# A change to a kernel

A Trainium2 kernel in raw Bass. Each change is traced through the code before it is run; then its result is given, and at the end why.

## The inputs

From the reference program:

~~~python
D_MODEL = 1024
BATCH = 1
SEQ = 256
DEPTH = 1
MIX_WIDTH = D_MODEL
POOL_WIDTH = MIX_WIDTH // 2
POOL_WINDOWS = (2, 4, 8, 16)
N_POOL_GROUPS = len(POOL_WINDOWS)
POOL_GROUP_WIDTH = POOL_WIDTH // N_POOL_GROUPS
ATTN_WIDTH = MIX_WIDTH - POOL_WIDTH
HEAD_DIM = 64
N_HEADS = ATTN_WIDTH // HEAD_DIM
IN_WIDTH = POOL_WIDTH + 3 * ATTN_WIDTH + N_HEADS
D_FF = 4 * D_MODEL
BLOCK_Q = 128
LN_EPS = 1e-5
NEG_INF = -1e30
ALPHA = float((2.0 * DEPTH) ** 0.25)
BETA = float((8.0 * DEPTH) ** -0.25)
DEPTH_2 = 2
N_MIXERS = 4
EPS = 1e-6
D_FF_2 = 2816
REL_BUCKETS = 32
REL_MAX_DIST = 2048
REL_HEADS = 8
A_HEADS = 8
A_HEAD_DIM = D_MODEL // A_HEADS
IDX_HEADS = 8
IDX_DIM = 64
TOPK_MAX = 256
Q_BLOCK = 128
A_SPLITS = (D_MODEL, 2 * D_MODEL, 3 * D_MODEL,
            3 * D_MODEL + IDX_HEADS * IDX_DIM,
            3 * D_MODEL + IDX_HEADS * IDX_DIM + IDX_DIM)
A_IN = 3 * D_MODEL + IDX_HEADS * IDX_DIM + IDX_DIM + IDX_HEADS
B_CHUNK = 128
B_HALF = 3 * D_MODEL
B_GROUPS = 8
def setup_inputs(seed=0):
    out = dict(first_inputs(seed))
    for name, value in second_inputs(seed + 1).items():
        if name != "x":
            out[name + "_2"] = value
    return out
def setup_inputs(seed=0):
    import zlib
    import numpy as np
    out = dict(_drawn_inputs(seed))
    spreads = {}
    factors = {'b_b_in_2': 3.995, 'b_ln_g_2': 3.398, 'b_ln_b_2': 8.0, 'b_b_sp_2': 3.303}
    for name, (base, spread) in spreads.items():
        noise = np.random.default_rng([zlib.crc32(name.encode()), seed]).standard_normal(out[name].shape)
        drawn = base * np.exp(spread * noise) if base else spread * noise
        out[name] = __import__('jax').numpy.asarray(drawn.astype(out[name].dtype))
    for name, factor in factors.items():
        out[name] = (out[name] * factor).astype(out[name].dtype)
    return out
~~~

## The kernel

This version passes the check below. Parts that the changes do not touch are left out, as marked.

~~~python
from collections import namedtuple
from contextlib import ExitStack
import numpy as np
import concourse.bass as bass
from concourse import mybir
F32 = mybir.dt.float32
F32R = mybir.dt.float32r
ACT = mybir.ActivationFunctionType
ALU = mybir.AluOpType
AX_X = mybir.AxisListType.X
P = 128
SEQ = 256
TT = SEQ // P
D = 1024
KD = D // P
N = 512
SLAB = 2048
RAW = 3
RING = 6
# ... lines 20 to 22 left out
HEADS = 8
# ... lines 24 to 33 left out
BUCKETS, MAX_DIST = 32, 2048
DISTS = 384
# ... lines 36 to 58 left out
    def upto(self, end):
        while self.next < min(end, self.total):
            self.one(self.next)
            self.next += 1
# ... lines 63 to 65 left out
Unit = namedtuple("Unit", "kind m i last to factor wait")
# ... lines 67 to 75 left out
def build(nc, dr):
    with ExitStack() as ctx:
# ... lines 78 to 83 left out
        def stage(name, signals, first=0, count=0):
            return namedtuple(name, "first end " + signals)(
                first, first + count, *[sem(f"{name}_{s}") for s in signals.split()])
        raw = sb("raw", [P, RAW, SLAB])
        whi = sb("whi", [P, RING, SLAB], F32R)
        wlo = sb("wlo", [P, RING, SLAB], F32R)
        vec = sb("vec", [P, VRING, VW])
        h = sb("h", [P, TT, D])
        xt = sb("xt", [P, 2, KD, SEQ], F32R)
        hid = sb("hid", [P, 2 * N])
        ht = sb("ht", [P, 2, 2, 4, SEQ], F32R)
        hlf = also("hlf", [P, 2, 1024], 4096)
# ... lines 96 to 102 left out
        acc = ctx.enter_context(nc.psum_tensor("acc", [P, 4, N], F32))
# ... lines 104 to 113 left out
        raw_loaded = [sem(f"raw_loaded{i}") for i in range(RAW)]
        vec_loaded = [sem(f"vec_loaded{i}") for i in range(VRING)]
        hi_done, lo_done, slab_used = sem("hi_done"), sem("lo_done"), sem("slab_used")
        const_loaded, half_set = sem("const_loaded"), sem("half_set")
        small_loaded, bands_loaded, h_loaded = sem("small_loaded"), sem("bands_loaded"), sem("h_loaded")
        x_hi, x_lo, piece_hi, piece_lo = sem("x_hi"), sem("x_lo"), sem("piece_hi"), sem("piece_lo")
        PIECES = [range(0, 1), range(1, 2), range(2, 4), range(4, 6), range(6, 8)]
        piece_loaded = [sem(f"piece_loaded{i}") for i in range(len(PIECES))]
# ... lines 122 to 129 left out
        PROJ = "unit_ready evac"
# ... lines 131 to 144 left out
        def slabs(n):
            at[0] += n
            return dict(first=at[0] - n, count=n)
        w_in = stage("w_in", PROJ, **slabs(8))
# ... lines 149 to 151 left out
        w_out = stage("w_out", "acc_ready", **slabs(4))
        l0 = stage("l0", LAYER)
        mlp = stage("mlp", "unit_ready crossed evac hid_ready hi_ready ht_ready acc_ready", **slabs(4 * (DFF1 // 512)))
        l1 = stage("l1", LAYER)
        ffa = stage("ffa", FUSED, **slabs(3 * (DFF2 // 256)))
        a_in = stage("a_in", PROJ, **slabs(15))
        idx = stage("idx", "rel_ready relu_ready rel_used wi_copied wi_turned")
        att2 = stage("att2", ATT)
        a_out = stage("a_out", "acc_ready", **slabs(4))
        ffb = stage("ffb", FUSED, **slabs(3 * (DFF2 // 256)))
        ffc = stage("ffc", FUSED, **slabs(3 * (DFF2 // 256)))
        b_in = stage("b_in", PROJ + " gelu_ready", **slabs(12))
        vln = stage("vln", LAYER + " done")
        mixb = stage("mixb", FUSED + " mix_ready", **slabs(4 * (HALF_B // 512)))
        ffd = stage("ffd", FUSED, **slabs(3 * (DFF2 // 256)))
        SLABS = at[0]
        f_mlp = fused_shape(mlp.first, mlp.end, DFF1 // 512, 4)
        f_mix = fused_shape(mixb.first, mixb.end, HALF_B // 512, 4)
        f_ffa, f_ffb, f_ffc, f_ffd = (fused_shape(s.first, s.end, DFF2 // 256, 2) for s in (ffa, ffb, ffc, ffd))
        n0, n1, n2, n3, n4, n5, n6, n7 = (norm_stage(i, order, end) for i, (order, end) in enumerate((
            (BY_TILE, f_mlp.start), (BY_TILE, f_ffa.start), (BY_HALF, ffa.end + RING), (BY_TILE, f_ffb.start),
            (BY_HALF, f_ffc.start), (BY_HALF, ffc.end + RING), (BY_HALF, f_ffd.start), (BY_TILE, 0))))
        pairs = (mm, tp)
        def unit_list(stg, parts):
            out, m, ready = [], stg.first, 0
            for kind, dest, step, factor in parts:
                for i in range(1 if kind == "wide" else 2):
                    last = kind == "wide" or i == 1
                    ready += not last
                    out.append(Unit(
                        kind=kind, m=m, i=i, last=last, to=None if dest is None else dest + i * step,
                        factor=factor,
                        wait=(slab_used, m + (1 if kind == "wide" else 2)) if last
                        else (stg.unit_ready, ready + (stg is w_in and m > stg.first))))
                m += 1 if kind == "wide" else 2
            assert m == stg.end
            return out
        IN_UNITS = unit_list(w_in, [("tokens", V1, N, None), ("turned", QT1, N, DH1 ** -0.5),
# ... lines 190 to 192 left out
        A_UNITS = unit_list(a_in, [("tokens", V2, D, None), ("wide", 0, 0, None), ("turned", None, 0, None),
                                   ("turned", QT2, N, None), ("turned", QT2 + D, N, None),
                                   ("turned", KT2, N, None), ("turned", KT2 + D, N, None),
                                   ("tokens", V2 + N, D, None)])
# ... lines 197 to 203 left out
        ptf, att = hlf[:, 0, :], hlf[:, 1, :]
        gate_raw = reg[:, U1:U1 + KD * GATE_W]
        gate_hi = ht[:, 1, 0, 0:2, :].rearrange("p q n -> p (q n)")[:, 0:KD * GATE_W]
        gate_w = gate_hi.rearrange("p (k n) -> p k n", k=KD)
# ... lines 208 to 220 left out
        def xn_tile(t):
            return hid[:, :] if t == 0 else reg[:, 0:D]
        def acc_done(eng, src, ready, last):
            if last:
                eng.wait_ge(slab_used, src.end)
# ... lines 226 to 232 left out
        def split_by(stg, f, c, i):
            if i == 1:
                return f.up[c + 1] + f.lead + 2 if c < f.chunks - 1 else stg.end + 4 - f.rows
# ... lines 236 to 238 left out
        def in_bank(stg, n):
            return (tp if stg is w_in and n in (Q_IN, Q_IN + 1) else mm)[:, n % 2, :]
        def unit_buf(c, i):
            return hid[:, i * N:(i + 1) * N]
        def pair_of(stg, i):
            return pairs[1 - i] if stg is mixb else pairs[i]
        def mixed_of(c, i):
# ... lines 246 to 270 stand in the diff
                load(m)
            for t in range(TT):
                for j in range(2):
                    if (t, j) == (1, 1):
                        sp.wait_ge(xn_ready_act, 1)
                    else:
                        sp.wait_ge(xn_ready, 2 * t + j + 1)
                    sp.dma_start(dr["out"][t * P:(t + 1) * P, j * N:(j + 1) * N],
                                 xn_tile(t)[:, j * N:(j + 1) * N]).then_inc(stored, 16)
            sp.wait_ge(stored, 16 * 2 * TT)
        @block.gpsimd
        def _(pq):
            def load_vec(v, free, count):
                if free is not None:
                    pq.wait_ge(free, count)
                src = dr["vectors"][v]
                pq.dma_start(vec[:, v % VRING, :],
# ... lines 288 to 290 left out
            def power(n, value, eps, t, ready, base=0, to=LRSTD):
                pq.wait_ge(ready, base + t + 1)
                steps[0] += 1
                nc.gpsimd.tensor_scalar(st[:, VAR + t:VAR + t + 1], st[:, value:value + 1], eps, None,
                                        ALU.add).then_inc(pool_step, 1)
                pq.wait_ge(pool_step, steps[0])
                nc.gpsimd.tensor_tensor(st[:, to + t:to + t + 1], st[:, VAR + t:VAR + t + 1],
                                        st[:, HALF:HALF + 1], ALU.pow).then_inc(n.rstd_ready, 1)
# ... lines 299 to 305 stand in the diff
                                (reg[0:BUCKETS, REL:REL + HEADS], "rel_table"),
                                (reg[:, POOLW:POOLW + 4 * P], "pool_w"),
                                (st[:, PSC:PSC + 4], "pool_scale"),
                                (st[0:HEADS, BF:BF + 1], "b_f"),
                                (st[:, GAIN:GAIN + 48], "gains"),
                                (st[:, BU:BU + 24], "bias_u")):
                pq.dma_start(place, dr[name]).then_inc(small_loaded, 16)
            nc.gpsimd.memset(st[:, HALF:HALF + 1], -0.5).then_inc(half_set, 1)
            pq.wait_ge(gates.cf_ready, 1)
            pq.dma_start(dr["forget"], reg[0:HEADS, NCF:NCF + SEQ]).then_inc(gates.cf_stored, 16)
            pq.wait_ge(gates.cf_stored, 16)
            rows = dr["forget"]
            pq.dma_start(forget[:, :, :].rearrange("p i n -> p (i n)"),
                         bass.AP(tensor=rows.tensor, offset=rows.offset, ap=[[0, P], [1, HEADS * SEQ]]))\
              .then_inc(gates.rows_loaded, 16)
            pq.wait_ge(w_in.evac, K_IN + 1)
            pq.dma_start(h[:, :, :].rearrange("p t d -> p (t d)")[:, 0:12 * P], dr["bands"])\
              .then_inc(bands_loaded, 16)
            pq.wait_ge(table_copied, 1)
            pq.dma_start(dr["table"], reg[0:HEADS, TABLE:TABLE + DISTS]).then_inc(table_stored, 16)
            pq.wait_ge(pool.d_ready, 2)
            for t in range(TT):
                pq.dma_start(h[:, t, :], dr["x"][t * P:(t + 1) * P, :]).then_inc(h_loaded, 16)
            for v in range(VRING):
                load_vec(v, att1.bias_ready, 4)
            pq.wait_ge(half_set, 1)
# ... lines 332 to 335 left out
            pq.wait_ge(table_stored, 16)
            table, tables = dr["table"], dr["tables"]
            pq.dma_start(tables, bass.AP(tensor=table.tensor, offset=table.offset,
                                         ap=[[0, P], [1, HEADS * DISTS]])).then_inc(tables_stored, 16)
            b_sp = dr["b_sp"]
            pq.dma_start(bspb[:, :, :].rearrange("p g n -> p (g n)"),
# ... lines 342 to 349 left out
            pq.wait_ge(n2.sum_ready, n2.groups + 4)
            pq.wait_ge(tables_stored, 16)
            pq.dma_start(htf[:, :].rearrange("p (i n) -> p i n", i=HEADS),
# ... lines 353 to 356 left out
            pq.wait_ge(n3.sum_ready, n3.groups + 4)
            pq.dma_start(reg[:, WSP:WSP + 8 * P], dr["w_sp"]).then_inc(wsp_loaded, 16)
            pq.wait_ge(wsp_loaded, 16)
# ... lines 360 to 365 left out
            pq.wait_ge(n5.sum_ready, n5.groups + 4)
            rows = dr["vectors"][FIRST_GATE]
            pq.dma_start(htf[:, :], bass.AP(tensor=rows.tensor, offset=rows.offset, ap=[[0, P], [1, 2 * VW]]))\
# ... lines 369 to 378 left out
            pq.wait_ge(first_sum, 1)
# ... lines 380 to 382 left out
            pq.wait_ge(pool_step, steps[0])
            pq.wait_ge(n7.sq_ready, n7.tiles + 2)
# ... lines 385 to 387 left out
            pq.wait_ge(pool_step, steps[0])
# ... lines 389 to 391 left out
        def _(act):
            def hi(m):
                act.wait_ge(raw_loaded[m % RAW], 16 * (m // RAW + (m % RAW == 2)))
                if m >= RING:
                    act.wait_ge(slab_used, m - RING + 1)
                nc.scalar.activation(whi[:, m % RING, :], raw[:, m % RAW, :], ACT.Copy).then_inc(hi_done, 1)
            splits = Splits(hi, SLABS)
            def tp_to_xt(ready, g, k, t, done):
                act.wait_ge(ready, g + 1)
                nc.scalar.activation(xt[:, 0, k:k + 4, t * P:(t + 1) * P], by_head(tp[:, g % 2, :]),
                                     ACT.Copy).then_inc(done, 1)
            def xt_hi(n, g):
                j, t = n.order[g]
                act.wait_ge(n.tp_ready, n.groups + g + 1)
                to, src = xt[:, 0, 4 * j:4 * j + 4, t * P:(t + 1) * P], by_head(acc[:, 2 * t + j, :])
                if n.gain is None:
                    ins = nc.scalar.activation(to, src, ACT.Copy)
                else:
                    for k in range(4):
                        at = n.gain + 4 * j + k
                        ins = nc.scalar.activation(to[:, k, :], src[:, k, :], ACT.Copy, scale=st[:, at:at + 1])
                ins.then_inc(n.hi_ready, 1)
            def square(n, t):
# ... lines 415 to 417 left out
                nc.scalar.activation(reg[:, JUNK:JUNK + D], h[:, t, :], ACT.Square,
                                     scale=D ** -0.5, accum_out=st[:, SQ + t:SQ + t + 1])\
# ... lines 420 to 433 left out
            def rb_copy(n):
                act.wait_ge(n.row_ready, n.rows + 1)
                nc.scalar.activation(rb[:, :], acc[:, 0, 0:SEQ], ACT.Copy).then_inc(n.rb_ready, 1)
            def fused(stg, f, n, gate):
                def crossed(c, i):
# ... lines 439 to 442 left out
                    nc.scalar.activation(halves_of(unit_buf(c, i)), pair[:, :, SEQ:N], ACT.Copy)\
                      .then_inc(stg.crossed, 1)
                def hidden_hi(c, i):
                    act.wait_ge(stg.hid_ready, 2 * c + i + 1)
                    if f.gated:
                        to, src = ht[:, c % 2, 0, i, :], unit_buf(c, i)[:, 0:SEQ]
                    else:
                        to = ht[:, c % 2, 0, 2 * i:2 * i + 2, :].rearrange("p q n -> p (q n)")
                        src = unit_buf(c, i)
                    nc.scalar.activation(to, src, ACT.Copy).then_inc(stg.hi_ready, 1)
# ... lines 453 to 489 left out
            def attention(a, tiles, base, end, between=None):
# ... lines 491 to 503 left out
                def turned(g):
                    if g >= 2:
                        act.wait_ge(a.pv_ready, g)
                    for kb in range(GROUPS[g][0] + 1):
                        n = key_blocks(g) + kb
                        act.wait_ge(a.tp_ready, n + 1)
                        nc.scalar.activation(ptf[:, place_of(g) + kb * N:place_of(g) + (kb + 1) * N],
                                             tp[:, n % 2, :], ACT.Copy).then_inc(a.pt_ready, 1)
# ... lines 512 to 514 left out
                if a is att1:
                    exps(0)
                    exps(1)
                    splits.upto(end + 3)
                    turned(0)
                    turned(1)
                    splits.upto(end + 4)
                    exps(2)
                    splits.upto(end + RING - 1)
# ... lines 524 to 527 left out
                    splits.upto(end + RING)
# ... lines 529 to 531 left out
                splits.upto(end + 1)
# ... lines 533 to 535 left out
                turned(1)
                splits.upto(end + 4)
                to_xt(0)
                exps(2)
                turned(2)
                exps(3)
                turned(3)
                splits.upto(end + RING - 1)
# ... lines 544 to 559 stand in the diff
            z, e = reg[0:HEADS, GZ:GZ + SEQ], reg[0:HEADS, GE:GE + SEQ]
            act.wait_ge(gates.z_ready, 1)
            nc.scalar.activation(e, z, ACT.Abs).then_inc(gates.abs_ready, 1)
            act.wait_ge(gates.abs_ready, 1)
            nc.scalar.activation(e, e, ACT.Exp, scale=-1.0).then_inc(gates.exp_ready, 1)
            act.wait_ge(gates.exp_ready, 1)
            nc.scalar.activation(e, e, ACT.Ln, bias=1.0).then_inc(gates.ln_ready, 1)
            splits.upto(w_in.end + 2)
            def pooled():
                for g in range(4):
                    act.wait_ge(pool.y_ready, g // 2 + 1)
                    nc.scalar.activation(xt[:, 0, g, :], mm[:, g // 2, g % 2 * SEQ:(g % 2 + 1) * SEQ], ACT.Copy,
                                         scale=st[:, PSC + g:PSC + g + 1]).then_inc(pool.hi_ready, 1)
            attention(att1, WIDTH // P, WIDTH // P, w_in.end, pooled)
# ... lines 574 to 578 left out
            def relus(g):
# ... lines 580 to 583 left out
                nc.scalar.activation(by_head(hlf[:, g % 2, 0:keys]), scores_of(g), ACT.Relu, scale=DI ** -0.5)\
# ... lines 585 to 591 left out
            attention(att2, D // P, 0, a_in.end)
# ... lines 593 to 597 left out
            for n, u in enumerate(B_UNITS):
# ... lines 599 to 601 left out
                v = reg[:, u.to:u.to + N]
# ... lines 603 to 609 left out
            for j, to, done in ((0, VAR + 1, first_sum), (1, SQ + 1, n7.sq_ready)):
                act.wait_ge(n7.sum_ready, n7.groups + j + 3)
                nc.scalar.activation(reg[:, JUNK + j * N:JUNK + (j + 1) * N], h[:, 1, j * N:(j + 1) * N], ACT.Square,
                                     scale=D ** -0.5, accum_out=st[:, to:to + 1]).then_inc(done, 1)
            act.wait_ge(product_ready, 1)
            act.wait_ge(n7.rstd_ready, n7.tiles + 2)
            x = xn_tile(1)[:, N:D]
            nc.scalar.activation(x, x, ACT.Copy, scale=st[:, RSTD + 1:RSTD + 2]).then_inc(xn_ready_act, 1)
        @block.vector
        def _(dve):
# ... lines 620 to 624 left out
            def lo(m):
                dve.wait_ge(hi_done, m + 1)
                nc.vector.tensor_tensor(wlo[:, m % RING, :], raw[:, m % RAW, :], whi[:, m % RING, :],
                                        ALU.subtract).then_inc(lo_done, 1)
            splits = Splits(lo, SLABS)
            def half(t, j):
# ... lines 631 to 635 left out
            def tp_to_xt(ready, g, k, t, done):
                dve.wait_ge(ready, g + 1)
                nc.vector.tensor_tensor(xt[:, 1, k:k + 4, t * P:(t + 1) * P], by_head(tp[:, g % 2, :]),
                                        xt[:, 0, k:k + 4, t * P:(t + 1) * P], ALU.subtract).then_inc(done, 1)
            def layer_sum(src, t, j):
                acc_done(dve, src, (2 if src is w_out else 1) + t, (t, j) == (1, 1))
                step(nc.vector.scalar_tensor_tensor(half(t, j), half(t, j), ALPHA, acc[:, 2 * t + j, :],
                                                    ALU.mult, ALU.add))
                step(nc.vector.bn_stats(st[:, BN + 6 * j:BN + 6 * j + 6], half(t, j)))
# ... lines 645 to 647 left out
            def layer_rest(l, n, t, v):
# ... lines 649 to 651 left out
                for j in range(2):
                    step(nc.vector.scalar_tensor_tensor(half(t, j), half(t, j), st[:, MV + 2 * t:MV + 2 * t + 1],
                                                        vec_of(v, N, j * N), ALU.subtract, ALU.mult))
                dve.wait_ge(l.rstd_ready, t + 1)
                for j in range(2):
                    ins = nc.vector.scalar_tensor_tensor(
                        half(t, j), half(t, j), st[:, LRSTD + t:LRSTD + t + 1], vec_of(v + 1, N, j * N),
                        ALU.mult, ALU.add)
                    ins.then_inc(n.sum_ready, 1)
            def rms(n, t, v):
# ... lines 662 to 664 left out
                for j in range(2):
                    nc.vector.scalar_tensor_tensor(xn_tile(t)[:, j * N:(j + 1) * N], half(t, j),
                                                   st[:, RSTD + t:RSTD + t + 1], vec_of(v, N, j * N),
                                                   ALU.mult, ALU.mult).then_inc(xn_ready, 1)
            def add_acc(n, src, g, factor, ready, last):
                j, t = n.order[g]
                acc_done(dve, src, ready, last)
                nc.vector.scalar_tensor_tensor(half(t, j), acc[:, 2 * t + j, :],
                                               st[:, RSTD + t:RSTD + t + 1] if factor is None else factor, half(t, j),
                                               ALU.mult, ALU.add).then_inc(n.sum_ready, 1)
            def xt_lo(n, g):
# ... lines 676 to 678 left out
                to, hi = xt[:, 1, place[0], place[1]], xt[:, 0, place[0], place[1]]
                src = by_head(acc[:, 2 * t + j, :])
                if n.gain is None:
                    ins = nc.vector.tensor_tensor(to, src, hi, ALU.subtract)
# ... lines 683 to 710 left out
            def fused(stg, f, n, unit):
# ... lines 712 to 721 left out
                def hidden_lo(c, i):
                    dve.wait_ge(stg.hi_ready, 2 * c + i + 1)
                    if f.gated:
                        x = unit_buf(c, i)[:, 0:SEQ]
                        hi, to = ht[:, c % 2, 0, i, :], ht[:, c % 2, 1, i, :]
                    else:
                        x = unit_buf(c, i)
                        hi, to = (ht[:, c % 2, part, 2 * i:2 * i + 2, :].rearrange("p q n -> p (q n)")
                                  for part in range(2))
                    nc.vector.tensor_tensor(to, x, hi, ALU.subtract).then_inc(stg.ht_ready, 1)
                splits.upto(f.start - f.gated)
                for c in range(f.chunks):
# ... lines 734 to 748 left out
                    for i in range(2):
# ... lines 750 to 759 left out
                        elif stg is mixb or f.gated and i == 0:
                            splits.upto(by)
                        elif f.gated and not last:
# ... lines 763 to 766 left out
                        elif stg is mlp:
# ... lines 768 to 782 left out
            def mixed_unit(c, i):
                if (c, i) == (0, 0):
                    dve.wait_ge(bsp_loaded, 16)
                first = 4 * c + 2 * i
                g = [(first + b) // 3 for b in range(2)]
# ... lines 788 to 794 left out
            def normalize_v(c, t):
                part = slice(c % 2 * N, c % 2 * N + N)
                if c < 2:
                    dve.wait_ge(gate_loaded, 16)
                    gain, shift = htf[:, 0:D][:, part], htf[:, D:2 * D][:, part]
# ... lines 800 to 806 left out
                step(nc.vector.scalar_tensor_tensor(x, x, st[:, MV + 2 * t:MV + 2 * t + 1], gain,
                                                    ALU.subtract, ALU.mult))
                nc.vector.scalar_tensor_tensor(x, x, st[:, LRSTD + t:LRSTD + t + 1], shift, ALU.mult, ALU.add)\
                  .then_inc(vln.done, 1)
            def attention(a, width, tiles, base, end, post, between, filler):
                def maxima(g):
# ... lines 813 to 820 left out
                    if a is att1:
                        cq = st[:, CQ + 8 * t + 4 * hh:CQ + 8 * t + 4 * hh + 4]
                        step(nc.vector.tensor_tensor(mx, mx, cq, ALU.add))
                        nc.vector.tensor_tensor(neg, cq, mx, ALU.subtract).then_inc(a.bias_ready, 1)
# ... lines 825 to 835 left out
                                            spread(st[:, REC:REC + 4], [[1, 4], [0, width]]), ALU.mult)\
                      .then_inc(a.att_ready, 1)
                    dve.wait_ge(a.att_ready, g + 1)
                def turned(t):
                    for j in range(tiles // 4):
                        tp_to_xt(a.hi_ready, tiles // 4 * t + j, base + 4 * j, t, a.xt_ready)
                if a is att1:
# ... lines 843 to 851 stand in the diff
                    splits.upto(end + 4)
                    turned(0)
                    scaled(2)
                    splits.upto(end + RING - 1)
                    scaled(3)
                    splits.upto(end + RING)
                    filler()
                    turned(1)
# ... lines 860 to 862 left out
                splits.upto(end + 1)
# ... lines 864 to 870 left out
                splits.upto(end + 4)
# ... lines 872 to 874 left out
                splits.upto(end + RING)
            def evacuate(stg, n, u):
                dve.wait_ge(*u.wait)
                if u.kind == "wide":
# ... lines 879 to 881 left out
                    for half in range(2):
                        ins = nc.vector.tensor_tensor(reg[64 * half:64 * half + 64, KI:KI + SEQ],
# ... lines 884 to 887 left out
                to = hid[:, u.i * N:(u.i + 1) * N] if queries else reg[:, u.to:u.to + N]
                if stg is a_in and u.kind == "tokens":
                    if n < 2:
                        dve.wait_ge(n2.rstd_ready, n2.tiles + u.i + 1)
                    ins = nc.vector.tensor_scalar(to, mm[:, n % 2, :], st[:, RSTD + u.i:RSTD + u.i + 1], None,
                                                  ALU.mult)
                elif stg is a_in:
                    ins = nc.vector.tensor_tensor(halves_of(to), halves_of(mm[:, n % 2, :]),
                                                  spread(rb[:, :], [[0, 2], [1, SEQ]]), ALU.mult)
                elif u.factor is None:
                    ins = nc.vector.tensor_copy(to, in_bank(stg, n))
                else:
                    ins = nc.vector.tensor_scalar(to, in_bank(stg, n), u.factor, None, ALU.mult)
# ... lines 901 to 906 left out
                                                     ALU.mult, ALU.mult))
            parts = 0
            for i, ks in enumerate(PIECES):
                dve.wait_ge(x_hi, i + 1)
                nc.vector.tensor_tensor(x_part(1, ks), x_piece(ks), x_part(0, ks), ALU.subtract).then_inc(x_lo, 1)
                if ks[-1] % 4 == 3:
                    dve.wait_ge(hi_done, ks[-1] // 4 + 1)
# ... lines 914 to 920 stand in the diff
                    dve.wait_ge(piece_hi, parts)
                    nc.vector.tensor_tensor(gate_w[:, :, GATE_LO:GATE_W],
                                            gate_raw.rearrange("p (k n) -> p k n", k=KD)[:, :, GATE_LO:GATE_W],
                                            gate_w[:, :, GATE_LO:GATE_W], ALU.subtract).then_inc(piece_lo, 1)
            for b in range(2):
                if b == 0:
# ... lines 927 to 933 stand in the diff
            splits.upto(4)
            z, e = reg[0:HEADS, GZ:GZ + SEQ], reg[0:HEADS, GE:GE + SEQ]
            cf = reg[0:HEADS, CF:CF + SEQ]
            dve.wait_ge(w_in.unit_ready, 2)
            dve.wait_ge(small_loaded, 7 * 16)
            nc.vector.tensor_scalar(z, gate_acc[0:HEADS, 0:SEQ], st[0:HEADS, BF:BF + 1], None, ALU.add)
            step(nc.vector.tensor_copy(e, gate_acc[GATE_LO:GATE_W, 0:SEQ]))
# ... lines 941 to 943 left out
            for n in range(2):
                evacuate(w_in, n, IN_UNITS[n])
            dve.wait_ge(gates.ln_ready, 1)
            step(nc.vector.scalar_tensor_tensor(z, z, 0.0, e, ALU.min, ALU.subtract))
# ... lines 948 to 950 left out
            evacuate(w_in, Q_IN, IN_UNITS[Q_IN])
            splits.upto(8)
            for n in (Q_IN + 1, K_IN):
                evacuate(w_in, n, IN_UNITS[n])
            splits.upto(9)
            evacuate(w_in, K_IN + 1, IN_UNITS[K_IN + 1])
            dve.wait_ge(const_loaded, 32)
            dve.wait_ge(gates.rows_loaded, 16)
            for to, at in ((bspb[:, :, :], 0), (forget[:, :, P:SEQ], P)):
                nc.vector.tensor_tensor(to, forget[:, :, at:at + P], spread(causal[:, :], [[0, HEADS], [1, P]]),
# ... lines 961 to 970 left out
            def pooled():
                evacuate(w_in, len(IN_UNITS) - 1, IN_UNITS[-1])
# ... lines 973 to 975 left out
                for g in range(4):
                    dve.wait_ge(pool.hi_ready, 2 * (g // 2) + 2)
                    nc.vector.scalar_tensor_tensor(xt[:, 1, g, :], mm[:, g // 2, g % 2 * SEQ:(g % 2 + 1) * SEQ],
                                                   st[:, PSC + g:PSC + g + 1], xt[:, 0, g, :],
                                                   ALU.mult, ALU.subtract).then_inc(pool.xt_ready, 1)
# ... lines 981 to 985 left out
            attention(att1, DH1, WIDTH // P, WIDTH // P, w_in.end, forget_and_mask, pooled, first_sums)
# ... lines 987 to 996 left out
            def index(g):
# ... lines 998 to 1001 left out
                for i in range(4):
                    rel = hlf[:, g % 2, i * keys:(i + 1) * keys]
# ... lines 1004 to 1006 left out
                    elif i < 3:
# ... lines 1008 to 1046 left out
            attention(att2, DH2, D // P, 0, a_in.end, bias_and_select,
# ... lines 1048 to 1054 left out
            def stats(n):
# ... lines 1056 to 1058 left out
                return nc.vector.bn_stats(st[:, at:at + 6], reg[:, u.to:u.to + N])
# ... lines 1060 to 1096 left out
        def _(pe):
# ... lines 1098 to 1111 left out
            def token_part(bank, m, t, ks, ready=None, release=False):
                for k in ks:
                    if k % 4 == 0:
                        pe.wait_ge(lo_done, m + k // 4 + 1)
# ... lines 1116 to 1122 left out
            def project(stg, n, u, middle=None):
# ... lines 1124 to 1127 left out
                elif u.kind == "turned":
                    for j in range(2):
                        if j == 1 and middle is not None:
                            middle()
                        for k in range(KD):
                            if k % 4 == 0:
                                pe.wait_ge(lo_done, u.m + k // 4 + 1)
# ... lines 1135 to 1141 left out
                else:
                    pe.wait_ge(lo_done, u.m + 1)
# ... lines 1144 to 1146 left out
            def out_part(stg, t, j, half):
                n = stg.end - stg.first
                m = stg.first + j
                pe.wait_ge(lo_done, m + 1)
# ... lines 1151 to 1154 left out
            def out_slab(stg, t, j):
                n = stg.end - stg.first
                m = stg.first + j
                if t == 0:
                    pe.wait_ge(lo_done, m + 1)
# ... lines 1160 to 1193 left out
            def fused(stg, f, norm, following=None):
# ... lines 1195 to 1199 left out
                def across(out, m, at, ks):
# ... lines 1201 to 1211 left out
                    pe.wait_ge(lo_done, m + ks[-1] // 4 + 1)
# ... lines 1213 to 1217 left out
                def across_tile(out, m, at, t, ks=range(KD)):
                    tile = slice(t * P, (t + 1) * P)
                    both = halves_of(out)[:, :, tile]
                    for k in ks:
                        if k % 4 == 0:
                            pe.wait_ge(lo_done, m + k // 4 + 1)
# ... lines 1224 to 1244 left out
                def up_by_half():
# ... lines 1246 to 1255 left out
                    across(bank(0, 1), f.up[0], at_of(0, 1), range(4, KD)).then_inc(stg.unit_ready, 1)
                    across(bank(1, 0), f.up[0], at_of(1, 0), range(4, KD))
                    across(bank(1, 1), f.up[0], at_of(1, 1), range(4, KD)).then_inc(slab_used, 1)
# ... lines 1259 to 1274 left out
                def down(c, q, t, half):
                    m = f.down[c] + q // 2
                    pe.wait_ge(lo_done, m + 1)
# ... lines 1278 to 1480 left out
            for i, ks in enumerate(PIECES):
                pe.wait_ge(x_lo, i + 1)
                if ks[-1] % 4 == 3:
                    pe.wait_ge(lo_done, ks[-1] // 4 + 1)
                else:
                    parts += 1
                    pe.wait_ge(piece_lo, parts)
                for t in range(TT):
                    for k in ks:
                        ins = product(mm[:, t, :], x_tile(k, t), col(k // 4, k % 4), k == 0, k == KD - 1)
                    if t == 0 and ks[-1] == KD - 1:
                        ins.then_inc(w_in.unit_ready, 1)
# ... lines 1493 to 1496 left out
                if i == GATE_PIECE:
                    parts += 1
                    pe.wait_ge(piece_lo, parts)
# ... lines 1500 to 1502 left out
            ins.then_inc(w_in.unit_ready, 1)
            def turned_pair(n):
                m = IN_UNITS[n].m
                for part in range(2):
                    if n == Q_IN and part == 0:
                        pe.wait_ge(piece_lo, parts + 1)
                    else:
                        pe.wait_ge(lo_done, m + part + 1)
                    for i in range(2):
                        for j in range(2):
                            for k in range(4 * part, 4 * part + 4):
                                if n == Q_IN and (i, j, k) == (0, 0, 2):
                                    pe.wait_ge(lo_done, m + 1)
# ... lines 1516 to 1520 left out
                                if (part, i, j, k) == (1, 0, 1, KD - 1):
                                    ins.then_inc(w_in.unit_ready, 1)
            turned_pair(Q_IN)
            pe.wait_ge(w_in.evac, 2)
            turned_pair(K_IN)
            def pool_unit(t, part):
                n = len(IN_UNITS) - 2 + t
                if part == 0:
                    pe.wait_ge(w_in.evac, n - 1)
# ... lines 1530 to 1541 left out
            pe.wait_ge(w_in.evac, len(IN_UNITS) - 2)
# ... lines 1543 to 1546 left out
            def pooled():
                pe.wait_ge(bands_loaded, 16)
                pe.wait_ge(w_in.evac, len(IN_UNITS))
# ... lines 1550 to 1610 left out
            def v_tile1(turn):
# ... lines 1612 to 1616 left out
                token_part(LAST_A % 2, u.m, u.i, range(4, KD), release=True)
            def v_ready(g):
                pe.wait_ge(a_in.evac, LAST_A + (g >= 2))
            attention(att2, score2, lambda kb, head: reg[:, V2 + kb * D + head * DH2:
                                                         V2 + kb * D + (head + 1) * DH2],
# ... lines 1622 to 1645 left out
def bands():
    s, to = np.arange(P)[:, None], np.arange(P)[None, :]
    out = np.zeros((P, 3, len(WINDOWS), P), np.float32)
    for g, w in enumerate(WINDOWS):
        back = to - s
        near = (back >= 0) & (back < w)
        out[:, 0, g] = near / np.minimum(to + 1, w) - (back == 0)
        out[:, 1, g] = near / w - (back == 0)
        out[:, 2, g] = (back + P < w) / w
    return out.reshape(P, -1)
def bucket_rows():
    d = np.maximum(SEQ - 1 - np.arange(DISTS), 0)
    half = BUCKETS // 2
    far = np.log(np.maximum(d, 1).astype(np.float32) / np.float32(half)) / np.float32(np.log(MAX_DIST / half))
    bucket = np.where(d < half, d, np.minimum(half + (far * np.float32(half)).astype(np.int32), BUCKETS - 1))
    return (np.arange(BUCKETS)[:, None] == bucket[None, :]).astype(np.float32)
def kernel(**inputs):
    import concourse.bacc as bacc
    from concourse.bass_utils import run_bass_kernel_spmd
    a = {k: np.asarray(v) for k, v in inputs.items()}
    x, w_in, w_mix = a["x"][0], a["w_in"][0], a["a_w_in_2"][0]
    q = WIDTH
    fout = 4 * WIDTH
    gate = np.zeros((D, GATE_W), w_in.dtype)
    gate[:, :HEADS] = gate[:, GATE_LO:GATE_LO + HEADS] = w_in[:, fout:fout + HEADS]
    qi, ki = 3 * D, 3 * D + HEADS * DI
    key = w_mix[:, ki:ki + DI]
    index = np.concatenate([key, w_mix[:, ki + DI:ki + DI + HEADS]], 1)
    def ffn(l, i):
        up, down = a["ffn_w_in_2"][l, i], a["ffn_w_out_2"][l, i]
        return fused_slabs(up, down, 256, DFF2 // 256,
                           lambda c: np.r_[256 * c:256 * c + 256, DFF2 + 256 * c:DFF2 + 256 * c + 256])
    b_in = a["b_w_in_2"][0]
    def cols(w, start):
        return column_slabs(w, np.r_[start:start + N])
    def paired(w, start):
# ... lines 1682 to 1688 stand in the diff
         cols(w_mix, 2 * D), wide_slab(index), paired(w_mix, qi),
         cols(w_mix, 0), cols(w_mix, N), cols(w_mix, D), cols(w_mix, D + N), cols(w_mix, 2 * D + N),
         row_slabs(a["a_w_out_2"][0]), ffn(0, 1), ffn(1, 0)]
        + [cols(b_in, HALF_B + N * c) for c in range(HALF_B // N)]
        + [fused_slabs(b_in, a["b_w_out_2"][0], 512, HALF_B // 512, lambda c: np.r_[512 * c:512 * c + 512]),
           ffn(1, 1)])
    g2 = a["norm_g_2"]
    gains = g2.reshape(6, KD, P).transpose(2, 0, 1).reshape(P, 48)
    rows = {"ln1_g": a["ln1_g"][0], "ln1_b": a["ln1_b"][0], "ln2_g": a["ln2_g"][0], "ln2_b": a["ln2_b"][0],
            "final": a["final_g_2"]}
    for j in range(3):
        part = slice(j * D, (j + 1) * D)
        rows[f"bias_v{j}"] = a["b_b_in_2"][0][HALF_B:][part]
        rows[f"gate_g{j}"], rows[f"gate_b{j}"] = a["b_ln_g_2"][0][part], a["b_ln_b_2"][0][part]
    s, to = np.arange(P)[None, :], np.arange(P)[:, None]
    arrays = {
# ... lines 1705 to 1711 stand in the diff
        "buckets": bucket_rows(),
        "rel_table": a["rel_table_2"],
        "pool_w": a["pool_w"][0].transpose(1, 0, 2).reshape(P, -1),
        "pool_scale": a["pool_scale"][0].reshape(4, P).T,
        "b_f": a["b_f"][0].reshape(HEADS, 1),
        "gate": gate.reshape(KD, P, GATE_W).transpose(1, 0, 2).reshape(P, -1),
        "w_sp": a["b_w_sp_2"][0].transpose(2, 0, 1).reshape(P, -1),
        "b_sp": a["b_b_sp_2"][0].reshape(1, -1),
        "gains": gains,
        "bias_u": a["b_b_in_2"][0][:HALF_B].reshape(24, P).T,
    }
    arrays = {k: np.ascontiguousarray(v) for k, v in arrays.items()}
    nc = bacc.Bacc("TRN2", target_bir_lowering=False, num_devices=1)
    dr = {k: nc.dram_tensor(f"{k}_dram", v.shape, F32, kind="ExternalInput").ap() for k, v in arrays.items()}
    dr["forget"] = nc.dram_tensor("forget_dram", [HEADS, SEQ], F32, kind="Internal").ap()
    dr["table"] = nc.dram_tensor("table_dram", [HEADS, DISTS], F32, kind="Internal").ap()
    dr["tables"] = nc.dram_tensor("tables_dram", [P, HEADS * DISTS], F32, kind="Internal").ap()
    dr["out"] = nc.dram_tensor("out_dram", [SEQ, D], F32, kind="ExternalOutput").ap()
    build(nc, dr)
    r = run_bass_kernel_spmd(nc, [{f"{k}_dram": v for k, v in arrays.items()}], core_ids=[0])
    return r.results[0]["out_dram"].reshape(1, SEQ, D)
~~~

## The check

Each version is built for the chip and then run in the instruction-level simulator with its race detector on. The run must end, and the outputs must be finite and agree with the reference within bounds. A version can fail by a data race, a semaphore race, a deadlock, NaN or inf, wrong values, a read of memory that it has not written, or a refusal by the build. The simulator fills memory that was never written with NaN and refuses most reads of bytes that still belong to an earlier tile.

## Change 1, to the kernel above

~~~diff
--- before.py
+++ after.py
@@ -246,25 +246,33 @@
             return acc[:, 1 + i, :] if c == 0 else pair_of(mixb, i)[:, 0, :]
         def halves_of(ap):
             return ap.rearrange("p (b n) -> p b n", b=2)
-        def x_piece(ks, x=None):
-            return (hlf if x is None else x)[:, ks[0] // 4, ks[0] % 4 * SEQ:(ks[-1] % 4 + 1) * SEQ]
+        firsts = raw[:, :, :].rearrange("p r n -> p (r n)").rearrange("p (k n) -> p k n", k=KD)
+        def piece(ks, x=firsts):
+            return x[:, ks[0]:ks[-1] + 1, :]
+        def x_piece(ks):
+            return firsts[:, ks[0]:ks[-1] + 1, 0:SEQ]
+        def w_piece(ks):
+            return firsts[:, ks[0]:ks[-1] + 1, SEQ:SEQ + N]
         def x_part(i, ks):
-            return xt[:, i, ks[0]:ks[-1] + 1, :].rearrange("p k n -> p (k n)")
-        def w_piece(w, ks):
-            return w[:, ks[0] // 4, ks[0] % 4 * N:(ks[-1] % 4 + 1) * N]
-        def slab_half(w, m, half):
-            return w[:, m, half * D:(half + 1) * D]
+            return xt[:, i, ks[0]:ks[-1] + 1, :]
+        def w_part(w, ks):
+            return w[:, ks[0] // 4, ks[0] % 4 * N:(ks[-1] % 4 + 1) * N].rearrange("p (k n) -> p k n", n=N)
+        def slab_half(w, half):
+            return w[:, 2, half * D:(half + 1) * D]
         block = ctx.enter_context(nc.Block())
         @block.sync
         def _(sp):
             def load(m):
-                if m >= RAW:
+                if m == 4:
+                    sp.wait_ge(piece_lo, 4)
+                elif m == 5:
+                    sp.wait_ge(lo_done, 2)
+                elif m >= RAW:
                     sp.wait_ge(lo_done, m - RAW + 1)
-                sp.dma_start(raw[:, m % RAW, :], dr["slabs"][m]).then_inc(raw_loaded[m % RAW], 16)
+                to = hlf[:, :, :].rearrange("p a n -> p (a n)") if m == 2 else raw[:, m % RAW, :]
+                sp.dma_start(to, dr["slabs"][m - 2]).then_inc(raw_loaded[m % RAW], 16)
             for i, ks in enumerate(PIECES):
-                sp.dma_start(x_piece(ks), x_piece(ks, dr["x_turned"])).then_inc(piece_loaded[i], 16)
-                sp.dma_start(w_piece(raw, ks), dr["slabs"][ks[0] // 4][:, ks[0] % 4 * N:(ks[-1] % 4 + 1) * N])\
-                  .then_inc(piece_loaded[i], 16)
+                sp.dma_start(piece(ks), piece(ks, dr["first"])).then_inc(piece_loaded[i], 16)
                 if i == GATE_PIECE:
                     sp.dma_start(gate_raw, dr["gate"]).then_inc(forget_loaded, 16)
             for m in range(2, SLABS):
@@ -299,7 +307,7 @@
             def rms(n):
                 for t in range(TT):
                     power(n, SQ + t, EPS, t, n.sq_ready, n.tiles, RSTD)
-            pq.wait_ge(piece_loaded[len(PIECES) - 1], 32)
+            pq.wait_ge(piece_loaded[len(PIECES) - 1], 16)
             pq.dma_start(idf[:, :], dr["identity"]).then_inc(const_loaded, 16)
             pq.dma_start(causal[:, :], dr["causal"]).then_inc(const_loaded, 16)
             for place, name in ((reg[0:BUCKETS, BUCK:BUCK + DISTS], "buckets"),
@@ -544,16 +552,16 @@
                 to_xt(1)
                 splits.upto(end + RING)
             for i, ks in enumerate(PIECES):
-                act.wait_ge(piece_loaded[i], 32)
+                act.wait_ge(piece_loaded[i], 16)
                 nc.scalar.activation(x_part(0, ks), x_piece(ks), ACT.Copy).then_inc(x_hi, 1)
-                nc.scalar.activation(w_piece(whi, ks), w_piece(raw, ks), ACT.Copy)\
+                nc.scalar.activation(w_part(whi, ks), w_piece(ks), ACT.Copy)\
                   .then_inc(hi_done if ks[-1] % 4 == 3 else piece_hi, 1)
                 if i == GATE_PIECE:
                     act.wait_ge(forget_loaded, 16)
                     nc.scalar.activation(gate_hi, gate_raw, ACT.Copy).then_inc(piece_hi, 1)
             act.wait_ge(raw_loaded[2], 16)
             for b in range(2):
-                nc.scalar.activation(slab_half(whi, 2, b), slab_half(raw, 2, b), ACT.Copy)\
+                nc.scalar.activation(slab_half(whi, b), hlf[:, b, :], ACT.Copy)\
                   .then_inc(hi_done if b == 1 else piece_hi, 1)
             splits.next = 3
             splits.upto(5)
@@ -843,9 +851,10 @@
                     maxima(0)
                     maxima(1)
                     evacuate(w_in, len(IN_UNITS) - 2, IN_UNITS[-2])
-                    splits.upto(end + 3)
+                    splits.upto(end + 2)
                     maxima(2)
                     between()
+                    splits.upto(end + 3)
                     maxima(3)
                     scaled(0)
                     scaled(1)
@@ -914,7 +923,7 @@
                 else:
                     parts += 1
                     dve.wait_ge(piece_hi, parts)
-                nc.vector.tensor_tensor(w_piece(wlo, ks), w_piece(raw, ks), w_piece(whi, ks), ALU.subtract)\
+                nc.vector.tensor_tensor(w_part(wlo, ks), w_piece(ks), w_part(whi, ks), ALU.subtract)\
                   .then_inc(lo_done if ks[-1] % 4 == 3 else piece_lo, 1)
                 if i == GATE_PIECE:
                     parts += 1
@@ -927,7 +936,7 @@
                     dve.wait_ge(piece_hi, parts + 1)
                 else:
                     dve.wait_ge(hi_done, 3)
-                nc.vector.tensor_tensor(slab_half(wlo, 2, b), slab_half(raw, 2, b), slab_half(whi, 2, b),
+                nc.vector.tensor_tensor(slab_half(wlo, b), hlf[:, b, :], slab_half(whi, b),
                                         ALU.subtract).then_inc(lo_done if b == 1 else piece_lo, 1)
             splits.next = 3
             step(nc.vector.memset(reg[0:HEADS, ONES:ONES + SEQ], 1.0))
@@ -1682,7 +1691,7 @@
         heads = start + np.arange(HEADS * 64).reshape(2, 2, 2, 64)
         return column_slabs(w, heads.transpose(0, 2, 1, 3).reshape(-1))
     slabs = np.concatenate(
-        [cols(w_in, 3 * q), paired(w_in, q), paired(w_in, 2 * q), cols(w_in, 0),
+        [paired(w_in, q), paired(w_in, 2 * q), cols(w_in, 0),
          row_slabs(a["w_out"][0]),
          fused_slabs(a["w_mlp1"][0], a["w_mlp2"][0], 512, DFF1 // 512, lambda c: np.r_[512 * c:512 * c + 512]),
          ffn(0, 0),
@@ -1705,7 +1714,7 @@
         "slabs": slabs,
         "vectors": np.stack([rows[v] for v in VECTORS]),
         "x": x,
-        "x_turned": x.T.reshape(KD, P, SEQ).transpose(1, 0, 2).reshape(P, 2, 1024),
+        "first": np.concatenate([x.T, w_in[:, 3 * q:3 * q + N]], 1).reshape(KD, P, -1).transpose(1, 0, 2),
         "identity": np.eye(P, dtype=np.float32),
         "causal": np.where(s <= to, 0.0, MASKED).astype(np.float32),
         "bands": bands(),
~~~

### Trace

1. Hunks in order.
 - Views: `firsts` recuts `raw` as 8 blocks of 768; new `piece`, `x_piece`, `w_piece`, `x_part`, `w_part`, `slab_half`.
 - `load`: new waits for m 4 and 5, `hlf` as the target of m 2, index `slabs[m - 2]`, one DMA per piece.
 - Pool: wait on `piece_loaded[4]` goes from 32 to 16.
 - ACT: piece waits 32 to 16; the halves of slab 2 read `hlf`.
 - DVE in att1: `lo(10)` moves behind `maxima(2)` and `between()`.
 - DVE pieces and halves use the new views.
 - Host: `slabs` loses its first two, `first` replaces `x_turned`.

2. Shapes. `raw` holds 3 * 2048 = 6144 floats = 8 * 768, and 768 = SEQ + N. `first` is `concatenate([x.T, w_in[:, 3*q:3*q+N]], 1)`, 1024 by 768, reshaped to (8, 128, 768) and turned to (128, 8, 768). Block k therefore holds x rows of k in 0:256 and the weights in 256:768. `x_part` and `x_piece` are both [P, n, 256]; `w_part` and `w_piece` are both [P, n, 512]. Partitions stay in dim 0, as the Trainium skill's SBUF page requires. The operands are legal.

3. Does the slab index hold? The old list began with `cols(w_in, 3 * q)`, slabs 0 and 1. That is now in `first`, and `range(2, SLABS)` reads `slabs[0]` to `slabs[SLABS-3]`. m = 2 gets `paired(w_in, q)`, as before. The index agrees.

4. Piece counts. Each `piece_loaded[i]` now gets one DMA of 16, and ACT and Pool wait for 16. They agree. The places that Pool then writes (identity, mask, tables in `reg` and `st`) are not `raw`.

5. Which blocks does each early slab load overwrite? Slot 0 is floats 0..2047: k0, k1 and part of k2. Slot 1 is 2048..4095: the rest of k2, k3, k4, part of k5. Slot 2 is 4096..6143: the rest of k5, k6, k7.
 - m = 3 waits `lo_done` 1, raised by the DVE weight subtract of piece 2 (k2, k3). ACT's reads are covered because DVE waited `x_hi` and `hi_done` first. Earlier DVE reads lie ahead in DVE's FIFO.
 - m = 4 waits `piece_lo` 4. Pieces 0, 1, 3 and the gate raise it. `GATE_PIECE` is not printed, but four increments need all of these, piece 3 included. The half of slab 2 is the fifth, as PE's `parts + 1` shows.
 - m = 5 waits `lo_done` 2, raised by piece 4's subtract, so k6 and k7 are finished with.
 The bytes of `raw` are safe in all three.

6. Later trips: m = 6 waits `lo_done` 4, which is `lo(3)`, the last reader of slot 0; m = 8 waits 6, which is `lo(5)` on slot 2. Since m = 2 is no longer in slot 2, the data of m = 5 need not wait for it.

7. What did the old wait of m = 5 also order? It was `lo_done` 3, raised by the second half of slab 2, hence after ACT passed `act.wait_ge(raw_loaded[2], 16)` and read load 2. Now it is `lo_done` 2. Both loads signal the same semaphore: `.then_inc(raw_loaded[m % RAW], 16)` with m = 2 and m = 5 both choosing `raw_loaded[2]`.

8. Is load 2 complete when load 5 is issued? On SP the order is pieces, load 2, load 3 after `lo_done` 1, load 4 after `piece_lo` 4, load 5 after `lo_done` 2. Each of these counts comes from pieces, which depend on `piece_loaded`. `piece_lo` 4 does not need the slab-2 half, which is the fifth increment. No chain passes through `raw_loaded[2]`, so SP may issue load 5 with load 2 still in flight.

9. Does queue order close this? The Trainium skill's DMA page says completion is not FIFO per issuing engine, and that the count of 16 is made of separate +1s from engines finishing independently. It warns by name about two DMAs in flight on one semaphore: the wait can pass on a mix of increments. Here ACT's wait for 16 can be met by part of load 2 and part of load 5, after which `slab_half(whi, b)` would copy from an `hlf` that has not fully landed. ACT's wait sits behind piece 4's copies and nothing places it before load 5's increments. It stays open. The threshold for m = 5, 16 * (1 + 1) = 32, counts both and is sound in itself. Semaphores 0 and 1 first count m = 3 and 4, whose successors m = 6 and 7 wait for `lo(3)` and `lo(4)`; they are ordered.

10. `hlf` itself: DVE half 0 waits `piece_hi`, half 1 waits `hi_done` 3, both after ACT's copies. The next writers `ptf` and `att` come in attention, after products that need `lo_done` 3. What `also` overlays is not printed.

11. Does the move of `lo(10)` deadlock? ACT's shown work up to `splits.upto(end + 3)`, `end + 4` and `end + RING - 1` reaches `hi(12)`. Load 12 waits `lo_done` 10, given by `upto(end + 2)` on DVE. `hi(13)` needs load 13, hence `lo_done` 11, now after `between()`. That DVE `between` waits `pool.hi_ready` from ACT's `pooled`, whose call is in unprinted lines around `splits.upto(end + RING)`. DVE's `maxima(3)` follows `between()`, so ACT's call has to precede `exps(3)` and what hangs on it; the few unprinted lines suggest it comes before `hi(13)`, though the line is not shown. PE's need for slab 10 belongs to `w_out`, whose inputs include the pooled values.

12. Weighing: values, shapes and the overwritten bytes of `raw` hold. A deadlock rests on unseen lines and looks unlikely. The fault that the printed lines show is load 5 signalling `raw_loaded[2]` without being ordered after ACT's wait for load 2, near the start of the kernel. It is present in the dependence structure whatever the timing, so a race detector should report it as a wait that different increments can meet. The forecast is a semaphore race.

Verdict before the run: it fails with a semaphore race (chance of passing: 15 in 100).

### Result

The version failed with a semaphore race.

~~~text
SemaphoreRace: Activation (I-690) waits for semaphore $102 raw_loaded2 >= 16, which can be met by SP (I-60) (incremented it to 16) and also by SP (I-66) (incremented it to 32): on hardware the wait may pass after either.
~~~

## Trying a fix

Steps 7 to 9 of the trace found this fault. Activation I-690 is `act.wait_ge(raw_loaded[2], 16)`; SP I-60, reaching 16, is load 2, and SP I-66, reaching 32, is load 5. Load 5's increments must be ordered after load 2's.

~~~diff
--- before.py
+++ after.py
@@ -268,4 +268,5 @@
                 elif m == 5:
                     sp.wait_ge(lo_done, 2)
+                    sp.wait_ge(raw_loaded[2], 16)
                 elif m >= RAW:
                     sp.wait_ge(lo_done, m - RAW + 1)
~~~

SP now issues load 5 only after all 16 increments of load 2, so ACT's wait for 16 can count load 2 alone, and 32 still means both. Load 2 waits for nothing, so the new wait cannot deadlock, and no count changes. The early `lo_done` 2 release stays. What remains is a fault hidden behind this one: the overlay of `hlf` or the unprinted place of ACT's `pooled` call. Both look unlikely. Chance of passing: 87 in 100.

The patched version passed the check.

The run confirms that the added wait removes the race and brings no deadlock; the patched version was not run on a chip. The patch cures the fault. "must be ordered after load 2's" is too strong: order after ACT's wait would also do. The patch gives up issuing load 5 while load 2 is in flight. A semaphore of its own for load 2 would keep that overlap, with lower counts in `hi`.

## Why change 1 failed

For a wait for at least a count, a later increment is safe when it is ordered after the wait, or after the increments that the wait counted. Before the change the generic wait, `lo_done` 3, gave the first order: that count follows DVE's second half, `hi_done` 3 and ACT's passed wait. A chip could, without such an order, read part of `hlf` stale; not run.

The trace in hindsight. The forecast was right. Steps 7 to 9 decided it, and the message bears them out. Recounted: 8 * 768 = 6144, slot boundaries 2048 and 4096, the fifth `piece_lo` for the slab-2 half, `lo_done` 4 for m = 6 and 6 for m = 8, 32 for m = 5. Step 11's deadlock doubt rested on left-out lines and a guess about where ACT calls `pooled`; the failing run does not settle it, but the patched version keeps `lo(10)` behind `between()` and its run ended, so that move does not deadlock. Step 10 left the overlay of `hlf` open; the patched version's run reported no fault there. Step 8 is loose where it takes each count from pieces alone: one of the four `piece_lo` increments is the gate's, which depends on `forget_loaded`; that chain does not pass through `raw_loaded[2]` either.

To carry over. When a change lowers the wait before a DMA because its destination is free, check whether the old wait also ordered that DMA on a semaphore it shares with an earlier DMA: where a wait counts the earlier DMA alone, the later DMA's increments must still come after that wait, or after the increments which that wait counts.
